# A change to a kernel

A Trainium2 kernel in Tile. Each change is traced through the code before it is run; then its result is given, and at the end why.

## The inputs

From the reference program:

~~~python
D_MODEL = 1024
BATCH = 1
SEQ = 512
DEPTH = 1
HEAD_DIM = D_MODEL // 16
RET_HEADS = 8
NSA_HEADS = 8
NSA_KV_GROUPS = 2
HEADS_PER_GROUP = NSA_HEADS // NSA_KV_GROUPS
RET_WIDTH = RET_HEADS * HEAD_DIM
NSA_WIDTH = NSA_HEADS * HEAD_DIM
MIX_WIDTH = RET_WIDTH + NSA_WIDTH
KV_WIDTH = NSA_KV_GROUPS * HEAD_DIM
RET_CHUNK = 128
RET_ROPE_BASE = 10000.0
NSA_ROPE_BASE = 500000.0
ROPE_DIM = HEAD_DIM // 4
CMP_BLOCK = 32
CMP_STRIDE = 16
CMP_HIDDEN = 256
SLC_BLOCK = 64
SLC_TOPK = 16
WINDOW = 512
NSA_QBLK = 64
NEG = -1e30
BIG = 1e9
EPS = 1e-6
SPLITS = (RET_WIDTH, RET_WIDTH, RET_WIDTH, RET_WIDTH, NSA_WIDTH, 6 * KV_WIDTH, 3 * NSA_HEADS, NSA_WIDTH)
PROJ_WIDTH = sum(SPLITS)
MLA_HEADS = 8
QK_NOPE = 64
QK_ROPE = 32
QK_HEAD = QK_NOPE + QK_ROPE
V_HEAD = 64
Q_LORA = 256
KV_LORA = 128
ROPE_THETA = 10000.0
Q_BLOCK = 128
RWKV_HEADS = 8
RWKV_HEAD = 64
RWKV_DIM = RWKV_HEADS * RWKV_HEAD
DECAY_LORA = 64
AAA_LORA = 64
GATE_LORA = 128
GN_EPS = 64e-5
PEER_HEADS = 8
TOPK = 16
def setup_inputs(seed=0):
    out = dict(first_inputs(seed))
    for name, value in second_inputs(seed + 1).items():
        if name != "x":
            out[name + "_2"] = value
    return out
def setup_inputs(seed=0):
    import zlib
    import numpy as np
    out = dict(_drawn_inputs(seed))
    spreads = {}
    factors = {'g_post': 3.475,
     'cmp_pe_k': 8.0,
     'cmp_w1_k': 3.345,
     'cmp_w2_k': 3.394,
     'cmp_pe_v': 8.0,
     'norm_mix_2': 5.172,
     'q_a_norm_2': 64.0,
     'w_uq_2': 19.383,
     'kv_a_norm_2': 64.0,
     'q_norm_2': 64.0,
     'k_norm_2': 64.0,
     'w_decay_up_2': 64.0,
     'w_aaa_up_2': 3.54,
     'aaa_base_2': 5.076,
     'k_k_2': 64.0,
     'k_a_2': 7.406,
     'r_k_2': 4.053,
     'ln_x_w_2': 64.0,
     'ln_x_b_2': 200.0,
     'norm_ffn_2': 37.6,
     'w_ukv_2': 4.844,
     'w_o_mla_2': 4.837,
     'decay_base_2': 8.0,
     'w_query_2': 8.0,
     'sub_keys1_2': 8.0,
     'sub_keys2_2': 8.0,
     'expert_down_2': 8.0,
     'expert_up_2': 8.0}
    for name, (base, spread) in spreads.items():
        noise = np.random.default_rng([zlib.crc32(name.encode()), seed]).standard_normal(out[name].shape)
        drawn = base * np.exp(spread * noise) if base else spread * noise
        out[name] = __import__('jax').numpy.asarray(drawn.astype(out[name].dtype))
    for name, factor in factors.items():
        out[name] = (out[name] * factor).astype(out[name].dtype)
    return out
~~~

## The kernel

This version passes the check below. Parts that the changes do not touch are left out, as marked.

~~~python
import math
from contextlib import ExitStack, contextmanager
import numpy as np
import concourse.bass as bass
import concourse.bacc as bacc
import concourse.tile as tile
from concourse import mybir
from concourse.bass_utils import run_bass_kernel_spmd
F32 = mybir.dt.float32
F32R = mybir.dt.float32r
BF = mybir.dt.bfloat16
F16 = mybir.dt.float16
# ... lines 13 to 15 left out
OP = mybir.AluOpType
# ... lines 17 to 19 left out
D = 1024
NC8 = 8
TWO_PI = 2.0 * math.pi
def rope_rows(dh, rot, base, tile_rows=128):
    half = rot // 2
    inv = np.power(float(base), -np.arange(half) / half).astype(np.float32)
    col = np.zeros(tile_rows, np.float32)
    perm = np.zeros((tile_rows, tile_rows), np.float32)
    for b in range(0, tile_rows, dh):
        for d in range(rot):
            col[b + d] = inv[d % half]
            if d < half:
                perm[b + d + half, b + d] = -1.0
            else:
                perm[b + d - half, b + d] = 1.0
    return col, perm
def shape_constants():
    c = {}
    c["ident"] = np.eye(128, dtype=np.float32)
    c["ones"] = np.ones((128, 128), np.float32)
# ... lines 40 to 62 left out
    names = ["ident", "ones", "bd1", "bd64", "perm_r", "perm_n", "perm_m", "cmp_bias", "negmask"]
# ... lines 64 to 129 left out
GSC = 32768.0
MG = 3
QP = ((0,0),(1,4000),(2,4000),(3,4000))
TAG = "o"
# ... lines 134 to 136 left out
class Kernel:
# ... lines 138 to 140 left out
    ND = 448
# ... lines 142 to 146 left out
        if self.dbg is not None and name in self.dbg:
            self.nc.sync.dma_start(self.dbg[name], ap)
    def pool(self, stack, name, bufs=1, space=None, side=None):
# ... lines 150 to 157 left out
    def ps(self, shape, name, tag="sm"):
        tag += self.s
        for t in (tag, "sm" + self.s, "pj"):
            if t in self.bank:
                break
        tag = t
        return self.psp.tile(shape, F32, name=name, tag=tag, bufs=self.bank[tag])
    @contextmanager
    def ahead(self, n, pool=None, rk=None, s="c"):
        old = self.s, self.wp, self.rk
        self.s, self.wp, self.rk = s, pool, rk
        with self.tc.high_priority(offset=n + 4000):
            yield
        self.s, self.wp, self.rk = old
# ... lines 172 to 179 left out
            self.nc.tensor.matmul(ps, wl, xh, start=False, stop=(i == n - 1))
    def mm(self, ps, l, r, start=True, stop=True):
        self.nc.tensor.matmul(ps, l, r, start=start, stop=stop)
    def cst(self, name):
        s, e = self.off[name]
        return self.consts[:, s:e]
    def col(self, i):
        s, _ = VEC["cols"]
        return self.vec[:, s + i:s + i + 1]
    def v(self, name):
        s, e = VEC[name]
        return self.vec[:, s:e]
    def sincos(self, pos, inv, sin_out, cos_out, wk):
        nc = self.nc
        ang = wk.tile([128, T], F32, name="ang")
        nc.vector.tensor_scalar(ang, pos, inv, None, op0=OP.mult)
        C1 = 6.28125
        rest = TWO_PI - C1
        C2 = float((np.array([rest], np.float32).view(np.uint32) & np.uint32(0xFFFFF000)).view(np.float32)[0])
        C3 = rest - C2
        M = 12582912.0
        for out, shift, add in ((sin_out, 0.0, 0.0), (cos_out, 0.25, math.pi / 2)):
            k = wk.tile([128, T], F32, name="k")
            nc.vector.tensor_scalar(k, ang, 1.0 / TWO_PI, shift, op0=OP.mult, op1=OP.add)
            nc.vector.tensor_scalar(k, k, M, None, op0=OP.add)
            nc.vector.tensor_scalar(k, k, M, None, op0=OP.subtract)
            r = wk.tile([128, T], F32, name="r")
            nc.vector.scalar_tensor_tensor(r, k, -C1, ang, op0=OP.mult, op1=OP.add)
            nc.vector.scalar_tensor_tensor(r, k, -C2, r, op0=OP.mult, op1=OP.add)
            nc.vector.scalar_tensor_tensor(r, k, -C3, r, op0=OP.mult, op1=OP.add)
            if add:
                nc.vector.tensor_scalar(r, r, add, None, op0=OP.add)
            nc.vector.tensor_scalar(r, r, math.pi, -math.pi, op0=OP.min, op1=OP.max)
            nc.scalar.activation(out, r, AF.Sin)
    def silu_cols(self, src, dst, wk):
        nc = self.nc
        th = wk.tile([128, 8], F32, name="sc_th", bufs=2)
        nc.scalar.activation(th, src, AF.Tanh, scale=0.5)
        t = wk.tile([128, 8], F32, name="sc_t", bufs=2)
        nc.vector.scalar_tensor_tensor(t, th, 1.0, src, op0=OP.add, op1=OP.mult)
        nc.vector.tensor_scalar(dst, t, 0.5, None, op0=OP.mult)
    def ada(self, w, s, b, mod, c0, step, wp, tag="sm", bufs=3, half=None):
        nc = self.nc
        n = 256 if half else 512
        ps = half() if half else self.ps([128, n], "ada_ps", tag)
        for k in range(NC8):
            for j in range(2):
                wt = wp.tile([128, n], F32, name="ada_w", bufs=bufs)
                nc.sync.dma_start(wt, w[k * 128:(k + 1) * 128, c0 + j * step:c0 + j * step + n])
                r = 64 * (k % 2) + 32 * j
                self.mm(ps[r:r + 32, :], s[:, k:k + 1].to_broadcast([128, 32]), wt, k < 2, k >= NC8 - 2)
        row = wp.tile([128, n], F32, name="ada_row")
        nc.scalar.activation(row, ps, AF.Copy)
        pt = half() if half else self.ps([128, n], "ada_pt", "tp")
        for k in range(n // 128):
            nc.tensor.transpose(pt[:, k * 128:(k + 1) * 128], row[:, k * 128:(k + 1) * 128], self.cst("ident"))
        q, d = c0 // 128, step // 128
        cols = lambda t: t[:, q:q + 2 * d].rearrange("p (j k) -> p j k", k=d)[:, :, 0:n // 128]
# ... lines 238 to 243 stand in the diff
        nc = self.nc
        nc.vector.tensor_tensor(t, r, r, op=OP.mult)
        nc.vector.scalar_tensor_tensor(t, t, -0.5, xe, op0=OP.mult, op1=OP.mult)
        nc.vector.scalar_tensor_tensor(r, t, 1.5, r, op0=OP.add, op1=OP.mult)
    def add_up(self, acc, sq):
        if acc is None:
            return sq
        self.nc.vector.tensor_tensor(acc, acc, sq, op=OP.add)
        return acc
    def rms_T(self, sq_chunks, wk, r_out, fine=False):
        nc = self.nc
        n = r_out.shape[1]
        self.ln_exp()
        ps = self.ps([128, n], "rms_ps")
        for i, c in enumerate(sq_chunks):
            self.mm(ps, self.cst("ones"), c, i == 0, i == len(sq_chunks) - 1)
        ln = wk.tile([128, n], F32, name="rms_ln")
        nc.scalar.activation(ln, ps, AF.Ln, bias=self.col(4), scale=1.0 / D)
        nc.scalar.activation(r_out, ln, AF.Exp, scale=-0.5)
        if fine:
            xe = wk.tile([128, n], F32, name="rms_xe")
            nc.vector.tensor_scalar(xe, ps, 1.0 / D, 1e-6, op0=OP.mult, op1=OP.add)
            self.newton(r_out, xe, ln)
    def norm_r(self, xt, wk, fine=False, added=False):
        nc, n = self.nc, xt[0].shape[1]
        sq = []
        for c in range(NC8):
            s = wk.tile([128, n], F32, name="nm_sq" if c or not added else "nm_acc", bufs=3)
            nc.scalar.activation(s, xt[c], AF.Square)
            sq = [self.add_up(sq[0] if sq else None, s)] if added else sq + [s]
        r = wk.tile([128, n], F32, name="nm_r")
        self.rms_T(sq, wk, r, fine)
        return r
    def norm_mod(self, xt, gs, shift, hi, lo, wk, r, cs=range(NC8)):
        nc, n = self.nc, hi.shape[2]
        for c in cs:
            t = wk.tile([128, n], F32, name="nm_t", bufs=3)
            nc.vector.scalar_tensor_tensor(t, xt[c], gs[:, c:c + 1], r, op0=OP.mult, op1=OP.mult)
            nc.scalar.activation(hi[:, c, :], t, AF.Identity, bias=shift[:, c:c + 1])
            nc.vector.scalar_tensor_tensor(lo[:, c, :], t, shift[:, c:c + 1], hi[:, c, :], op0=OP.add, op1=OP.subtract)
    def ring(self, name):
        k, bufs = self.rk
        dt = F32 if name == "w_raw" else F32R
        return self.wp.tile([128, k, 128], dt, name=name + self.s, bufs=bufs[name == "w_raw"])
    def weights(self, bufs):
        self.wx = ExitStack()
        self.wp, self.rk = self.pool(self.wx, "w"), (8, bufs)
    def rings(self):
        return [self.ring(n) for n in ("w_raw", "w_hi", "w_lo")]
    def load(self, w_dram, kc, eng=None):
        w, wh, wl = self.rings()
        self.nc.sync.dma_start(w[:, :kc, :], w_dram)
        self.split(wh[:, :kc, :], wl[:, :kc, :], w[:, :kc, :], eng)
        return wh, wl
    def proj(self, w_dram, hi, lo, kc, out_ps, m=128, eng=None):
        wh, wl = w_dram if isinstance(w_dram, tuple) else self.load(w_dram, kc, eng)
        outs = out_ps if isinstance(out_ps, list) else [out_ps]
        n = hi.shape[2] // len(outs)
        for i, o in enumerate(outs):
            ts = slice(i * n, i * n + n)
# ... lines 304 to 306 left out
        ps = self.ps([128, T], "rope_ps")
        self.mm(ps, perm, q)
        t2 = wk.tile([128, T], F32, name="rope_t2", bufs=2)
        nc.vector.tensor_tensor(t2, ps, S, op=OP.mult)
# ... lines 311 to 313 left out
    def to_tokens(self, src, rows, dst):
        nc = self.nc
        ps = self.ps([128, 4, 128], "tt_ps", "tp")
        for b in range(4):
            nc.tensor.transpose(ps[:, b, :rows], src[:rows, b * 128:(b + 1) * 128], self.cst("ident")[:rows, :rows])
        nc.scalar.activation(dst, ps[:, :, :rows], AF.Copy)
    def attn_head(self, qk, gate, PT, wk):
        nc = self.nc
        for i in range(4):
# ... lines 323 to 340 left out
            for j in range(i + 1):
                nc.tensor.transpose(pt[:, j, :], e[:, j * 128:(j + 1) * 128], self.cst("ident"))
            nc.scalar.activation(PT[:, 0:i + 1, i, :], pt[:, 0:i + 1, :], AF.Copy)
    def setup(self):
# ... lines 345 to 353 left out
        nc.vector.tensor_copy(self.identb, self.cst("ident"))
        self.maskb = p.tile([128, 128], BF, name="maskb")
        nc.vector.tensor_copy(self.maskb, self.cst("negmask"))
        self.mod1 = p.tile([128, 24], F32, name="mod1")
        self.mod2 = p.tile([128, 48], F32, name="mod2")
        self.silu1 = p.tile([128, 8], F32, name="silu1")
        self.silu2 = p.tile([128, 8], F32, name="silu2")
        with self.tc.high_priority(offset=9000):
            self.silu_cols(self.v("c"), self.silu1, p)
        self.silu_cols(self.v("c2"), self.silu2, p)
# ... lines 364 to 366 left out
    def first(self):
        nc, a = self.nc, self.a
        I = self.cst("ident")
        order, idx = w_in_tiles()
        mod = self.mod1
        lo_, hi_, full = slice(0, 64), slice(64, 128), slice(0, 128)
# ... lines 373 to 375 left out
        mix = keep.tile([128, NC8, T], F32, name="mix")
        hid = ExitStack()
        hp = self.pool(hid, "h1")
        hh = hp.tile([128, NC8, T], F32R, name="hh")
        hl = hp.tile([128, NC8, T], F32R, name="hl")
# ... lines 381 to 393 left out
        with self.tc.high_priority(offset=5000):
            x = twk.tile([128, NC8, T], F32, name="x")
            for c in range(0, NC8, 2):
                nc.sync.dma_start(x[:, c:c + 2, :], a["xT"].rearrange("(c p) t -> p c t", p=128)[:, c:c + 2, :])
            xs = [x[:, c, :] for c in range(NC8)]
            r = self.norm_r(xs, twk, True, True)
        with self.tc.high_priority(offset=4000):
            self.ada(a["w_ada"], self.silu1, self.v("b_ada"), mod, 0, 1024, twk, bufs=16)
        loaded = {nm: self.load(a["w_in"][idx[nm]], NC8) for nm in PRE}
        for c0 in (0, 4):
            if c0:
                self.ada(a["w_ada"], self.silu1, self.v("b_ada"), mod, 512, 1024, twk, bufs=16)
            cs = slice(c0, c0 + 4)
            nc.vector.scalar_tensor_tensor(self.gs[0][:, cs], mod[:, 8 + c0:12 + c0], 1.0, self.v("g_pre")[:, cs], op0=OP.add, op1=OP.mult)
            self.norm_mod(xs, self.gs[0], mod[:, 0:8], hh, hl, twk, r, range(c0, c0 + 4))
        tw.close()
        wk = self.pool(hid, "wk1")
        def project(name):
            o = self.ps([128, T], "pj", "pj")
            self.proj(loaded.get(name, a["w_in"][idx[name]]), hh, hl, NC8, o)
            return o
        def raw(name, scale=1.0):
            o = project(name)
            q = wk.tile([128, T], F32, name="q_raw", bufs=3)
            nc.scalar.activation(q, o, AF.Copy, scale=scale)
# ... lines 419 to 439 left out
        for kv, nm in enumerate(("kc", "vc")):
# ... lines 441 to 443 left out
            for g in range(2):
                gr = slice(g * 64, g * 64 + 64)
                for par in range(2):
                    src = o[gr, :].rearrange("p (n m r) -> p r m n", m=8, r=2)
                    for half in range(2):
                        s_ = src[:, par, :, half:half + 31]
                        nc.vector.tensor_tensor(
                            zp[par * 64:par * 64 + 64, g, half * 8:half * 8 + 8, 0:31], s_,
                            pe[gr, kv, par, half * 8:half * 8 + 8].unsqueeze(2).to_broadcast([64, 8, 31]), op=OP.add)
# ... lines 453 to 459 left out
        for i in range(4):
            q = raw(f"nq{i}", 0.125)
            self.rope_T(q, self.cst("perm_n"), *tab["n"], [(nq[:, i, :], full)], wk)
# ... lines 463 to 467 left out
        for c in range(NC8):
            r = slice(c % 4 * 32, c % 4 * 32 + 32)
# ... lines 470 to 476 left out
        nc.scalar.activation(gt, gt, AF.Tanh, scale=0.5)
        nc.vector.tensor_scalar(gt, gt, 1.0, 0.5, op0=OP.add, op1=OP.mult)
        th = cp.tile([128, 256], F32, name="c_th")
        nc.scalar.activation(th, hps, AF.Tanh, scale=0.5)
# ... lines 481 to 486 left out
        nc.scalar.activation(hT, htp, AF.Copy, scale=0.5)
# ... lines 488 to 493 left out
        self.mm(kps2, self.cst("perm_n"), kc)
# ... lines 495 to 500 left out
        for g in range(2):
            gr = slice(g * 64, g * 64 + 64)
# ... lines 503 to 514 left out
        for nm in "sw":
            q = raw("k" + nm)
            self.rope_T(q, self.cst("perm_n"), *tab["n"], [(q, full)], wk)
# ... lines 518 to 521 left out
        cb = self.cst("cmp_bias")
        for b in range(4):
            sc = self.ps([128, 8, 32], "cs")
# ... lines 525 to 542 left out
                                    z_.unsqueeze(3).to_broadcast([128, 4, 2, 32]), op=OP.mult)
            pt = self.ps([128, 2, 128], "c_pt", "tp")
            for g in range(2):
                nc.tensor.transpose(pt[:, g, :], P[:, g].rearrange("p h n -> p (h n)"), I)
            nc.scalar.activation(pct[:, :, b * 128:(b + 1) * 128], pt, AF.Copy)
        for p in range(4):
            o = project(f"ng{p}")
            th = wk.tile([128, T], F32, name="th", bufs=2)
            nc.scalar.activation(th, o, AF.Tanh, scale=0.5)
            nc.vector.scalar_tensor_tensor(mix[:, 4 + p, :], th, 1.0, o, op0=OP.add, op1=OP.mult)
        cx.close()
        tx.close()
        rp = self.pool(ns, "ret")
        np_ = self.pool(ns, "nsa")
        pz.close()
        self.banks(pz, pj=1, sm=2, o=1, smc=2, tpc=1, oc=1)
        n0 = []
        for p in range(4):
            n0.append(self.tc.cur_priority)
            qz = rp.tile([128, 2, T], F32, name="qz", bufs=2)
            nc.gpsimd.memset(qz[hi_, 0, :], 0.0)
            nc.gpsimd.memset(qz[lo_, 1, :], 0.0)
            self.rope_T(raw(f"rq{p}"), self.cst("perm_r"), *tab["r"], [(qz[lo_, 0, :], lo_), (qz[hi_, 1, :], hi_)], wk)
            rk = rp.tile([128, T], F32, name="rk", bufs=2)
            self.rope_T(raw(f"rk{p}"), self.cst("perm_r"), *tab["r"], [(rk, full)], wk)
            rv = rp.tile([128, 4, 128], F32, name="rv", bufs=2)
            self.to_tokens(raw(f"rv{p}"), 128, rv)
            og = project(f"rg{p}")
            th = wk.tile([128, T], F32, name="th", bufs=2)
            nc.scalar.activation(th, og, AF.Tanh, scale=0.5)
            nc.vector.scalar_tensor_tensor(mix[:, p, :], th, 1.0, og, op0=OP.add, op1=OP.mult)
            dec = rp.tile([128, 2, T], F32, name="dec", bufs=2)
            nc.sync.dma_start(dec, a["dec"][:, 2 * p:2 * p + 2, :])
            po = self.ps([128, T], "ret_o", "o")
            for j in range(4):
                n = T - 128 * j
                for par in range(2):
                    sc = self.ps([128, T], "ret_s")
                    self.mm(sc[:, :n], rk[:, j * 128:(j + 1) * 128], qz[:, par, j * 128:])
                    P = rp.tile([128, T], F32, name="ret_P", bufs=3)
                    nc.vector.tensor_tensor(P[:, :n], sc[:, :n], dec[:, par, :n], op=OP.mult)
                    self.mm(po[par * 64:par * 64 + 64, j * 128:], rv[:, j, par * 64:par * 64 + 64], P[:, :n], j == 0, j == 3)
            oc = rp.tile([128, T], F32, name="ln_o")
            nc.scalar.activation(oc, po, AF.Copy)
            mu = self.ps([128, T], "ln_mu")
            self.mm(mu, self.cst("bd64"), oc)
            nc.vector.tensor_tensor(oc, oc, mu, op=OP.subtract)
            sq = rp.tile([128, T], F32, name="ln_sq")
            nc.scalar.activation(sq, oc, AF.Square)
            self.ln_exp()
            var = self.ps([128, T], "ln_var")
            self.mm(var, self.cst("bd64"), sq)
            rs = rp.tile([128, T], F32, name="ln_rs")
            nc.scalar.activation(rs, var, AF.Ln, bias=self.col(5))
            nc.scalar.activation(rs, rs, AF.Exp, scale=-0.5)
            t = rp.tile([128, T], F32, name="ln_t")
            nc.vector.tensor_scalar(sq, var, 1e-5, None, op0=OP.add)
            self.newton(rs, sq, t)
# ... lines 601 to 610 stand in the diff
                po = self.ps([128, T], "nsa_o", "o")
                for g in range(2):
                    h = p + 4 * g
                    gr = slice(g * 64, g * 64 + 64)
                    self.mm(po[gr, :], vcz[:, g, p, :], pct[:, g, :], True, False)
                    for ai, nm in ((1, "s"), (2, "w")):
                        PT = np_.tile([128, 4, 4, 128], F32, name="PT", bufs=2)
                        self.attn_head([(qs[:, h, :], kk[nm][:, g, :]), (qs[gr, h, :], kl[nm][gr, :])], lambda i: gt[:, i, h * 3 + ai:h * 3 + ai + 1], PT, np_)
                        for j in range(4):
                            self.mm(po[gr, j * 128:], vt[nm][:, j, gr], PT[:, j, j:, :], False, ai == 2 and j == 3)
                nc.vector.scalar_tensor_tensor(mix[:, 4 + p, :], po, 0.5, mix[:, 4 + p, :], op0=OP.mult, op1=OP.mult)
        ns.close()
        hid.close()
        self.hx = ExitStack()
        hp = self.pool(self.hx, "h2", side="right")
        self.h2 = [hp.tile([128, NC8, T], F32R, name=n) for n in ("hh2", "hl2")]
        self.x_ctx = ExitStack()
        xp = self.pool(self.x_ctx, "x1", side="right")
        x = self.x = xp.tile([128, NC8, T], F32, name="x1")
        nc.sync.dma_start(x, a["xT"].rearrange("(c p) t -> p c t", p=128))
        ow = ExitStack()
        ms = self.pool(ow, "mixs")
        mixh = ms.tile([128, NC8, T], F32R, name="mixh")
        mixl = ms.tile([128, NC8, T], F32R, name="mixl")
        wa_, wb_, op_ = [self.pool(ow, n) for n in ("ow_a", "ow_b", "ow")]
        cs = (4, 5, 6, 7, 0, 1, 2, 3)
        for c in cs:
            self.split(mixh[:, c, :], mixl[:, c, :], mix[:, c, :])
        W = []
        for m in range(8):
            w = self.ring("w_raw")
            nc.sync.dma_start(w, a["w_out"][m])
            W.append([self.ring(n) if m < 2 else (wa_ if m < 4 else wb_).tile([128, NC8, 128], F32R, name="o" + n, bufs=2 if m < 4 else 4) for n in ("w_hi", "w_lo")])
            self.split(W[m][0], W[m][1], w)
        H2 = T // 2
        y = mix
        for hs in (slice(0, H2), slice(H2, T)):
            sq = []
            for m in range(8):
                o = self.ps([128, H2], "wo", ("smc", "tpc", "smc", "oc")[m % 4])
                self.mm3(o, [(W[m][0][:, c, :], W[m][1][:, c, :], mixh[:, c, hs], mixl[:, c, hs]) for c in cs])
                nc.scalar.activation(y[:, m, hs], o, AF.Copy)
                s_ = op_.tile([128, H2], F32, name="nm_sq" if m else "y_acc", bufs=3 if m else 1)
                nc.scalar.activation(s_, o, AF.Square)
                sq = [self.add_up(sq[0] if sq else None, s_)]
            r = op_.tile([128, H2], F32, name="y_r")
            self.rms_T(sq, op_, r, True)
            for c in range(NC8):
                t = op_.tile([128, H2], F32, name="nm_t", bufs=3)
                nc.vector.scalar_tensor_tensor(t, y[:, c, hs], self.gg[:, c:c + 1], r, op0=OP.mult, op1=OP.mult)
                eng = nc.gpsimd if c % 3 == 2 else nc.vector
                eng.tensor_tensor(x[:, c, hs], x[:, c, hs], t, op=OP.add)
            nc.sync.dma_start(a["x1_d"].rearrange("(c p) t -> p c t", p=128)[:, :, hs], x[:, :, hs])
            xs = [x[:, c, hs] for c in range(NC8)]
            self.norm_mod(xs, self.gs[1], self.mod2[:, 0:8], self.h2[0][:, :, hs], self.h2[1][:, :, hs], op_, self.norm_r(xs, op_))
        _, idx = w_in2_tiles()
        qw = []
        for i, nm in enumerate(("qa0", "qa1", "kva", "kr")):
            w = self.ring("w_raw")
            nc.sync.dma_start(w, a["w_in2"][idx[nm]])
            qw.append([self.ring(n) if i < 2 else wa_.tile([128, NC8, 128], F32R, name="o" + n, bufs=2) for n in ("w_hi", "w_lo")])
# ... lines 672 to 674 left out
        for hs in (slice(0, H2), slice(H2, T)):
            for (wh, wl), o in zip(qw, self.qa):
                self.mm3(o[:, hs], [(wh[:, c, :], wl[:, c, :], hh[:, c, hs], hl[:, c, hs]) for c in range(NC8)])
# ... lines 678 to 682 left out
    def rms_rows(self, chunks, n, g, hi, lo, wk):
        nc = self.nc
        acc = self.ps([128, T], "rr_ps")
        for i, c in enumerate(chunks):
            sq = wk.tile([128, T], F32, name="ut", bufs=4)
            nc.scalar.activation(sq, c, AF.Square)
            self.mm(acc, self.cst("ones"), sq, i == 0, i == len(chunks) - 1)
        self.ln_exp()
        r = wk.tile([128, T], F32, name="rr_r")
        nc.scalar.activation(r, acc, AF.Ln, bias=self.col(4), scale=1.0 / n)
        nc.scalar.activation(r, r, AF.Exp, scale=-0.5)
# ... lines 694 to 697 left out
    def second(self):
        nc, a = self.nc, self.a
        I = self.cst("ident")
        order, idx = w_in2_tiles()
        mod = self.mod2
# ... lines 703 to 705 left out
        def project(name):
            o = self.ps([128, T], "pj", "pj")
            self.proj(a["w_in2"][idx[name]], hh, hl, NC8, o)
# ... lines 709 to 761 left out
        nc.scalar.activation(gd, gd, AF.Tanh, scale=0.5)
# ... lines 763 to 767 left out
        def gates(ms):
            for m in ms:
                o = project(f"gate{m}")
                g = gp.tile([128, T], F32, name="g_t", bufs=2)
                nc.scalar.activation(g, o, AF.Tanh, scale=0.5)
# ... lines 773 to 780 left out
        self.wp = u_
# ... lines 782 to 795 left out
        def sums(src, col, c0, n):
            sq = u_.tile([128, T], F32, name="ut", bufs=4)
            nc.scalar.activation(sq, src, AF.Square)
            for b in range(4):
                self.mm(ms[:, b, col:col + n], sq[:, b * 128:(b + 1) * 128], ind[:, c0:c0 + n])
        qr = [shp.tile([128, T], F32, name=f"qa{r}") for r in range(2)]
        up_q = [(qf[:, 2 * p, :], 2 * p, 0, 2) for p in range(4)] + [(qr[r], 8 + 4 * r, 2, 4) for r in range(2)]
        for i, (dst, col, c0, n) in enumerate(up_q):
# ... lines 804 to 806 left out
            sums(o, col, c0, n)
# ... lines 808 to 816 left out
        for b in range(4):
            o = self.ps([128, T], "pj", "pj")
            bl = slice(b * 128, (b + 1) * 128)
# ... lines 820 to 826 left out
        nc.scalar.activation(y0, y0, AF.Exp, scale=-0.5)
# ... lines 828 to 842 left out
        pe, lo64, hi64 = slice(64, 96), slice(0, 64), slice(64, 128)
# ... lines 844 to 847 left out
        def rope_pe(src, e, g):
# ... lines 849 to 851 left out
            self.mm(p2, self.cst("perm_m"), src)
# ... lines 853 to 859 left out
        for p in range(4):
# ... lines 861 to 866 left out
            for h in (2 * p, 2 * p + 1):
                r, j = divmod(h, 4)
                jr = slice(32 * j, 32 * j + 32)
# ... lines 870 to 878 left out
        BE = self.pool(gx, "be", side="right").tile([128, 4, T], F32, name="BE")
        gates(range(self.G1, self.G2))
        px = ExitStack()
        with self.ahead(self.tc.cur_priority - n0, s="d"):
            rp = self.pool(px, "rwp")
            w_dd = rp.tile([128, 2, T], F32, name="w_dd")
            nc.sync.dma_start(w_dd, a["w_dd"])
            w_gu = rp.tile([128, T], F32, name="w_gu")
            nc.sync.dma_start(w_gu, a["w_gu"])
            H2 = T // 2
            smask = rp.tile([128, H2], F32, name="smask")
            nc.gpsimd.memset(smask, 1.0)
            nc.gpsimd.memset(smask[:, 0:H2:64], 0.0)
            c1 = rp.tile([128, 12], F32, name="c1")
# ... lines 893 to 898 left out
            for p in range(4):
                sq = rp.tile([128, T], F32, name="k_sq", bufs=1)
                nc.scalar.activation(sq, KA[:, p, :], AF.Square, scale=self.v("k_k")[:, p:p + 1])
                z = self.ps([128, T], "z", "sm")
                self.mm(z, self.cst("bd1"), sq)
# ... lines 904 to 906 left out
            nc.scalar.activation(NR, NR, AF.Exp, scale=-0.5)
            for p in range(4):
                cs = slice(p * 128, (p + 1) * 128)
                for q in range(2):
                    hs = slice(q * H2, (q + 1) * H2)
                    tl = lambda name: rp.tile([128, H2], F32, name=name, bufs=2)
# ... lines 913 to 915 left out
                    self.mm(z[:, 0], w_dd[:, 0, cs], wa[:, hs])
                    self.mm(z[:, 1], w_dd[:, 1, cs], wa[:, hs])
                    L = tl("L")
                    nc.scalar.activation(L, z[:, 0], AF.Tanh, scale=0.5, bias=c1[:, p:p + 1])
                    A_ = tl("A_")
                    nc.scalar.activation(A_, z[:, 1], AF.Tanh, scale=0.5, bias=c1[:, 4 + p:5 + p])
# ... lines 922 to 925 left out
                    nc.scalar.activation(P, LL, AF.Exp, scale=-CD)
                    iP = tl("iP")
                    nc.scalar.activation(iP, LL, AF.Exp, scale=CD)
                    nc.vector.tensor_scalar(A_, A_, 1.0, 0.5, op0=OP.add, op1=OP.mult)
                    z = self.ps([128, H2], "z", "sm")
                    self.mm(z, w_gu[:, cs], gd[:, hs])
# ... lines 932 to 934 left out
                    nc.vector.scalar_tensor_tensor(kk, k, self.v("k_k")[:, p:p + 1], NR[:, p, hs], op0=OP.mult, op1=OP.mult)
                    nc.vector.tensor_tensor(al[:, :, 1:], ch_(kk)[:, :, 1:], ch_(P)[:, :, :63], op=OP.mult)
                    nc.vector.tensor_copy(al[:, :, 0:1], ch_(kk)[:, :, 0:1])
                    nc.vector.tensor_copy(PC[:, p, 4 * q:4 * q + 4], ch_(P)[:, :, 63])
                    nc.vector.tensor_tensor(kk, kk, A_, op=OP.mult)
                    nc.vector.tensor_tensor(BE[:, p, hs], kk, iP, op=OP.mult)
                    nc.scalar.activation(A_, A_, AF.Identity, scale=self.v("k_a")[:, p:p + 1], bias=c1[:, 8 + p:9 + p])
                    nc.vector.tensor_tensor(k, k, A_, op=OP.mult)
                    sq = tl("sq")
                    nc.vector.scalar_tensor_tensor(sq, r, self.v("r_k")[:, p:p + 1], k, op0=OP.mult, op1=OP.mult)
                    nc.vector.tensor_tensor(k, k, iP, op=OP.mult)
                    z = self.ps([128, H2], "z", "sm")
                    self.mm(z, self.cst("bd1"), sq)
                    gb = rp.tile([128, 2, H2], F32, name="gb", bufs=2)
                    nc.scalar.activation(gb[:, 0], g_, AF.Copy, scale=self.v("ln_x_w")[:, p:p + 1])
                    nc.vector.tensor_tensor(gb[:, 1], z, v, op=OP.mult)
                    nc.vector.scalar_tensor_tensor(gb[:, 1], gb[:, 1], self.v("ln_x_b")[:, p:p + 1], g_, op0=OP.add, op1=OP.mult)
                    nc.sync.dma_start(a["gb_d"][p, :, :, hs], gb)
                    nc.vector.tensor_tensor(r, r, P, op=OP.mult)
        ax = ExitStack()
        with self.ahead(self.tc.cur_priority - n0):
            at = self.pool(ax, "mla_at")
            for p in range(4):
                po = self.ps([128, T], "mla_o", "o")
                for par in range(2):
                    h = 2 * p + par
                    PT = at.tile([128, 4, 4, 128], F32, name="PT", bufs=2)
                    self.attn_head([(qf[0:96, h, :], kf[0:96, h, :])], None, PT, at)
                    for j in range(4):
                        self.mm(po[par * 64:par * 64 + 64, j * 128:], vt[:, j, h * 64:(h + 1) * 64], PT[:, j, j:, :],
                                j == 0, j == 3)
                nc.scalar.activation(qf[:, 2 * p, :], po, AF.Copy)
        ax.close()
        px.close()
        ox = ExitStack()
        keep = self.pool(ox, "o2", side="right")
        oh = keep.tile([128, 4, T], F32R, name="oh")
        ol = keep.tile([128, 4, T], F32R, name="ol")
        for p in range(4):
            self.split(oh[:, p, :], ol[:, p, :], qf[:, 2 * p, :])
        ml.close()
        wax.close()
        pz.close()
        self.banks(pz, pj=1)
        bank = self.ps([128, 2, 256], "pj2", "pj")
        turn = [0]
        def half():
            turn[0] ^= 1
            return bank[:, turn[0], :]
        fp = self.pool(ox, "meet", side="right")
        for m in range(8):
            g = gp.tile([128, T], F32, name="g_t", bufs=2)
            nc.sync.dma_start(g, a["gate_d"][m])
            os = [half() for _ in range(2)]
            self.proj(a["w_o_mla"][m], oh, ol, 4, os)
            for i, o in enumerate(os):
                t = g[:, 256 * i:256 * i + 256]
# ... lines 992 to 999 stand in the diff
        nc.vector.tensor_scalar(gh, mod[:, 16:24], 0.5, None, op0=OP.mult)
        x2 = [t[:, i, :] for t in (V, KA) for i in range(4)]
        def meet(t0):
            ts = slice(t0, t0 + 256)
            for m in range(8):
                o2 = half()
                if m % 2 == 0:
                    w, wh, wl = self.rings()
                    nc.sync.dma_start(w.rearrange("p (m c) k -> p m c k", m=2), a["w_o_rwkv"][m:m + 2].rearrange("m p c k -> p m c k"))
                    self.split(wh, wl, w, nc.gpsimd if t0 else None)
                c0 = m % 2 * 4
                self.mm3(o2, [(wh[:, c0 + c, :], wl[:, c0 + c, :], oh[:, c, ts], ol[:, c, ts]) for c in range(4)])
                g = fp.tile([128, 2, 256], F32, name="m_g", bufs=MG)
                nc.sync.dma_start(g[:, 0, :], a["gate_d"][8 + m][:, ts])
                nc.sync.dma_start(g[:, 1, :], a["om_d"][m][:, ts])
                nc.vector.scalar_tensor_tensor(g[:, 0, :], g[:, 0, :], 1.0, o2, op0=OP.add, op1=OP.mult)
                nc.vector.tensor_tensor(g[:, 0, :], g[:, 0, :], g[:, 1, :], op=OP.add)
                self.split(hh[:, m, ts], hl[:, m, ts], g[:, 0, :])
            yield
            for m in range(8):
                if m == MS:
                    yield
                x = x2[m][:, ts]
                nc.sync.dma_start(x, a["x1_d"][m * 128:(m + 1) * 128, ts])
                o = half()
                self.proj(a["w_out2"][m], hh[:, :, ts], hl[:, :, ts], NC8, o, eng=nc.gpsimd if t0 and m in PL else None)
                nc.vector.scalar_tensor_tensor(x, o, gh[:, m:m + 1], x, op0=OP.mult, op1=OP.add)
                nc.sync.dma_start(a["x2_d"][m * 128:(m + 1) * 128, ts], x)
        first = self.ahead(self.tc.cur_priority - n0)
        first.__enter__()
        pz2 = ExitStack()
        beside = self.bank, self.psp
        self.banks(pz2, ac=3, bc=3, sc=1)
        core = self.bank, self.psp
        Y = AR[:, :, 0, :]
        cx = ExitStack()
        cp = self.pool(cx, "core")
        cq = self.pool(cx, "state")
        rwc = cp.tile([128, 8, 128], F32, name="rwc")
        nc.sync.dma_start(rwc, a["rwc"])
        mk = lambda i, n: rwc[:, i, :].unsqueeze(1).to_broadcast([128, n, 128])
        Ib = I.unsqueeze(1).to_broadcast([128, 4, 128])
        S = None
        for b in range(4):
            bl = slice(b * 128, (b + 1) * 128)
            GT = cq.tile([128, 4, 2, 64], F32, name="GT", bufs=2)
            HH = cq.tile([128, 4, 2, 64], F32, name="HH", bufs=2)
            for hf in range(2):
                ab = "ab"[hf]
                pr = slice(2 * hf, 2 * hf + 2)
                pcb = PC[:, pr, 2 * b:2 * b + 2].unsqueeze(3).to_broadcast([128, 2, 2, 64])
                c4 = lambda t: t.rearrange("p a (c s) -> p a c s", s=64)
                Bp = cp.tile([128, 2, 128], F32, name="Bp", bufs=1)
                nc.vector.tensor_tensor(c4(Bp), c4(BE[:, pr, bl]), pcb, op=OP.mult)
                Kp = cp.tile([128, 2, 128], F32, name="Kp", bufs=1)
                nc.vector.tensor_tensor(c4(Kp), c4(KA[:, pr, bl]), pcb, op=OP.mult)
                AN = cp.tile([128, 4, 128], F32, name="AN", bufs=2)
                tok = cp.tile([128, 3, 4, 64], F32, name="tok", bufs=2)
# ... lines 1058 to 1067 left out
                for q in range(2):
                    p = 2 * hf + q
                    for par in range(2):
                        gr = slice(par * 64, par * 64 + 64)
# ... lines 1072 to 1082 left out
                nc.scalar.activation(AN[:, :, 64:128], nv, AF.Copy, scale=-1.0)
# ... lines 1084 to 1122 left out
                for h in range(4):
                    q, par = divmod(h, 2)
                    gr = slice(par * 64, par * 64 + 64)
# ... lines 1126 to 1130 left out
                for c in range(2):
                    cr = slice(c * 64, c * 64 + 64)
                    o = self.ps([128, 2, 2, 64], "gh", ab)
                    for h in range(4):
                        q, par = divmod(h, 2)
                        gr = slice(par * 64, par * 64 + 64)
# ... lines 1137 to 1139 left out
                    nc.scalar.activation(GT[:, pr, c], o[:, 0], AF.Copy, scale=-1.0)
                    nc.scalar.activation(HH[:, pr, c], o[:, 1], AF.Copy)
            for c in range(2):
                tc_ = slice(b * 128 + c * 64, b * 128 + c * 64 + 64)
# ... lines 1144 to 1147 left out
                else:
                    o = self.ps([128, 2, 4, 64], "ss", "s")
                    for h in range(8):
                        p, par = divmod(h, 2)
                        gr = slice(par * 64, par * 64 + 64)
# ... lines 1153 to 1163 left out
            for ps_ in ((slice(0, 4),) if b < 3 else (slice(0, 2), slice(2, 4))):
# ... lines 1165 to 1167 left out
                self.mm(mu_, self.cst("bd64"), Yb)
# ... lines 1169 to 1172 left out
                self.mm(var, self.cst("bd64"), sq)
                rs = sq
                nc.scalar.activation(rs, var, AF.Ln, bias=self.col(6))
                nc.scalar.activation(rs, rs, AF.Exp, scale=-0.5)
# ... lines 1177 to 1203 left out
        half = lambda: self.ps([128, 256], "pj2", "pj")
        for _ in more:
            pass
        for ts in (slice(0, 256), slice(256, T)):
            xs = [t[:, ts] for t in x2]
            self.norm_mod(xs, self.gs[2], mod[:, 24:32], hh[:, :, ts], hl[:, :, ts], np_, self.norm_r(xs, np_, added=True))
# ... lines 1210 to 1214 left out
    def third(self):
        nc, a = self.nc, self.a
        mod = self.mod2
        I = self.cst("ident")
# ... lines 1219 to 1235 left out
        dn = [p.tile([128, D], F32, name=f"dn{i}") for i in range(8)]
        up = [p.tile([128, D], F32, name=f"up{i}") for i in range(14)]
        htok = p.tile([128, 4, D], F32, name="htok")
# ... lines 1239 to 1252 left out
        def dot(g, b, out):
            junk = kp.tile([128, D], F32, name="junk")
            nc.vector.scalar_tensor_tensor(junk, g, 1.0, htok[:, b, :], op0=OP.mult, op1=OP.mult, accum_out=out)
        for h in range(8):
            VI = []
            for half in range(2):
                o = self.ps([128, T], "pj", "pj")
                self.proj(a["w_query"][2 * h + half], hh, hl, NC8, o)
# ... lines 1261 to 1263 left out
                for b in range(4):
                    self.mm(sp[:, b, :], q[:, b * 128:(b + 1) * 128], sk[:, half, :])
                s_ = kp.tile([128, 4, 128], F32, name="s3", bufs=2)
                nc.scalar.activation(s_, sp, AF.Copy)
                v = VA[:, 2 * h + half]
                ix = kp.tile([128, 4, 8], U32, name=f"ix{half}", bufs=2)
# ... lines 1270 to 1272 left out
                fi = kp.tile([128, 4, 8], F32, name=f"fi{half}", bufs=2)
                if half == 0:
# ... lines 1275 to 1279 left out
            if h == 0:
                for b in range(4):
                    for c0 in (0, 4):
                        o = self.ps([128, 4, 128], "ht", "sm")
                        for c in range(4):
                            for i, t in enumerate((hh, hl)):
                                self.mm(o[:, c, :], t[:, c0 + c, b * 128:(b + 1) * 128].bitcast(F32), I, i == 0, i == 1)
                        nc.scalar.activation(htok[:, b, c0 * 128:c0 * 128 + 512], o.rearrange("p c t -> p (c t)"), AF.Copy)
# ... lines 1288 to 1322 left out
        for b in range(4):
            for k in range(SL):
                junk = kp.tile([128, D], F32, name="junk")[:, 0:8 * NCD]
# ... lines 1326 to 1348 left out
        self.mm(fps, self.cst("ones"), fl[:, 3:4])
        odd = self.res.tile([128, 1], I32, name="odd")
        nc.vector.tensor_copy(odd, fps)
        for b in range(4):
            bl = slice(b * 128, (b + 1) * 128)
            x = kp.tile([128, NC8, 128], F32, name="x_o", bufs=2)
# ... lines 1355 to 1357 left out
            for k in range(n):
# ... lines 1359 to 1361 left out
                nc.scalar.activation(dg, I, AF.Copy, scale=w)
                for c_ in range(NC8):
                    self.mm(ys[c_ // 4][:, c_ % 4, :], g[:, c_ * 128:(c_ + 1) * 128], dg, k == 0 and c_ % 4 == 0, k == n - 1 and c_ % 4 == 3)
            for c_ in range(NC8):
                nc.vector.scalar_tensor_tensor(x[:, c_, :], ys[c_ // 4][:, c_ % 4, :], mod[:, 40 + c_:41 + c_], x[:, c_, :],
# ... lines 1367 to 1375 left out
    def general(self, pz):
        nc, a = self.nc, self.a
        self.weights((2, 5))
        KS, ND = self.KS, self.ND
        NG = T - ND
        NJ = 128 * NG // 128
        mod = self.mod2
        I = self.cst("ident")
# ... lines 1384 to 1386 left out
        def acts(i, out, eng=None):
            o = self.ps([128, ND], "A", "pj")
            self.proj(a["ed"][i], hh[:, :, 0:ND], hl[:, :, 0:ND], NC8, o, eng=eng)
# ... lines 1390 to 1395 left out
        rp = self.pool(rx, "route")
        ap = self.pool(rx, "aside")
        self.banks(pz, pj=2, pjc=2, smc=3, tpc=1)
        sk = rp.tile([128, 2, 128], F32, name="sk")
        nc.sync.dma_start(sk, a["sub_keys"])
        iota = rp.tile([128, 128], F32, name="iota")
# ... lines 1402 to 1410 left out
        kp = self.wp = self.pool(kx, "topk")
        EV = rp.tile([128, 4, 8, 16], F32, name="EV")
        EI = rp.tile([128, 4, 8, 16], F32, name="EI")
        GR = ((0, 1, 16), (1, 1, 8), (2, 2, 5), (4, 4, 3), (8, 8, 1))
        NCD = 54
        for h in range(8):
            VI = []
            for half in range(2):
                o = self.ps([128, T], "pj", "pj")
                self.proj(a["w_query"][2 * h + half], hh, hl, NC8, [o[:, 0:256], o[:, 256:T]] if h == 0 else o, eng=nc.gpsimd)
# ... lines 1421 to 1423 left out
                for b in range(4):
                    self.mm(sp[:, b, :], q[:, b * 128:(b + 1) * 128], sk[:, half, :])
                s_ = kp.tile([128, 4, 128], F32, name="s3", bufs=2)
                nc.scalar.activation(s_, sp, AF.Copy)
                v = kp.tile([128, 4, 16], F32, name=f"v{half}", bufs=2)
                ix = kp.tile([128, 4, 16], U32, name=f"ix{half}", bufs=2)
# ... lines 1430 to 1436 left out
                fi = kp.tile([128, 4, 16], F32, name=f"fi{half}", bufs=2)
                nc.vector.tensor_copy(fi, ix)
                if half == 0:
# ... lines 1440 to 1479 left out
        for s_ in range(2):
            js = slice(384 + s_ * NJ, 384 + (s_ + 1) * NJ)
# ... lines 1482 to 1492 left out
        for nm, src in (("i1", f1), ("i2", f2), ("gt", gx.rearrange("p b k -> p (b k)"))):
# ... lines 1494 to 1496 left out
            t = rp.tile([128, T], F32, name="t_" + nm)
            nc.scalar.activation(t, tp.rearrange("p b t -> p (b t)"), AF.Copy, scale=GSC if nm == "gt" else 1.0)
            TT.append(t)
        gh = rp.tile([128, T], F16, name="gh")
        nc.vector.tensor_copy(gh, TT[2])
        gr = rp.tile([128, T], F32, name="gr")
# ... lines 1503 to 1506 left out
        iota16 = rp.tile([128, 128], F16, name="iota16")
# ... lines 1508 to 1512 left out
        for t0, TB in [(ND - ND % 128, ND % 128)] * (ND % 128 > 0) + [(t, 128) for t in range(0, ND - 127, 128)]:
            stage = [gp.tile([128, 64, 128], F32, name="stage", bufs=3)[:, :, 0:TB] for _ in range(2)]
            for q in range(0, TB, 4):
                o = self.ps([128, 4, 128], "G", "sm")
                for j in range(4):
# ... lines 1518 to 1523 left out
                    if t % 10 in ASH:
                        nc.scalar.activation(o2l, o2h, AF.Copy, scale=gr[:, t:t + 1])
# ... lines 1526 to 1529 left out
                for s_ in range(2):
                    nc.scalar.activation(stage[s_][:, :, q:q + 4], o[:, :, 64 * s_:64 * s_ + 64].rearrange("p t i -> p i t"), AF.Copy,
                                         scale=1.0 / GSC)
# ... lines 1533 to 1540 left out
        for c in range(NC8):
# ... lines 1542 to 1551 left out
        yt = xp.tile([128, D], F32, name="yt")
        nc.gpsimd.memset(yt, 0.0)
        def gather(table, j):
            g = xp.tile([128, D], F32, name="v3", bufs=4)
# ... lines 1556 to 1570 left out
        acc = xp.tile([128, NC8, ND], F32, name="acc")
# ... lines 1572 to 1575 left out
        for g0 in range(0, 128, GS):
            grp = []
            for i in order[g0:g0 + GS]:
# ... lines 1579 to 1585 left out
                v = xp.tile([128, D], F32, name="v3", bufs=4)
                nc.sync.dma_start(v, a["eu"][i * 128:(i + 1) * 128, :])
                vh = xp.tile([128, D], F32R, name="vh", bufs=6)
                vl = xp.tile([128, D], F32R, name="vl", bufs=6)
# ... lines 1590 to 1597 left out
            if g0 + 2 * GS == 128:
                for _ in steps:
                    pass
                yps = self.ps([128, NC8, NG], "yt_ps", "sm")
                for c in range(NC8):
                    self.mm(yps[:, c, :], yt[:, c * 128:(c + 1) * 128], pair)
                yT = xp.tile([128, NC8, NG], F32, name="yT")
                nc.scalar.activation(yT, yps, AF.Copy)
            for c in range(NC8):
                cs = slice(c * 128, (c + 1) * 128)
                o = self.ps([128, ND], "out", ("o" if c % 2 else "sm"))
                self.mm3(o, [(vh[:, cs], vl[:, cs], ph, pl) for vh, vl, ph, pl in grp])
                if g0 == 0:
                    nc.scalar.activation(acc[:, c, :], o, AF.Copy)
                else:
                    nc.vector.tensor_tensor(acc[:, c, :], acc[:, c, :], o, op=OP.add)
                if g0 + GS == 128:
                    x = xp.tile([128, T], F32, name="x_out", bufs=4)
                    nc.sync.dma_start(x, a["x2_d"][cs, :])
                    gate = mod[:, 40 + c:41 + c]
                    nc.vector.scalar_tensor_tensor(x[:, ND:T], yT[:, c, :], gate, x[:, ND:T], op0=OP.mult, op1=OP.add)
                    nc.vector.scalar_tensor_tensor(x[:, 0:ND], acc[:, c, :], gate, x[:, 0:ND], op0=OP.mult, op1=OP.add)
                    nc.sync.dma_start(a["out"][cs, :], x)
# ... lines 1621 to 1641 left out
def pack_vecs(inp, cols):
# ... lines 1643 to 1652 left out
    add("b_ada", inp["b_ada"])
# ... lines 1654 to 1656 left out
    add("b_ada2", inp["b_ada_2"])
# ... lines 1658 to 1667 left out
def layout(inputs):
# ... lines 1669 to 1673 left out
    d["w_ada"] = g["w_ada"][0]
# ... lines 1675 to 1688 left out
    d["w_ada2"] = g["w_ada_2"][0]
# ... lines 1690 to 1713 left out
def scratch(nc, aps):
    for name, shape in (("x1_d", (D, T)), ("x2_d", (D, T)), ("gb_d", (4, 128, 2, T)),
                        ("gate_d", (16, 128, T)), ("om_d", (8, 128, T)), ("g_d", (128, 128, Kernel.ND)), ("ga_d", (Kernel.KS, 128, Kernel.ND))):
        aps[name] = nc.dram_tensor(name, shape, F32).ap()
def kernel(**inputs):
# ... lines 1719 to 1723 left out
    aps["out"] = nc.dram_tensor("out_T", (D, T), F32, kind="ExternalOutput").ap()
# ... lines 1725 to 1732 left out
    return np.ascontiguousarray(r.results[0]["out_T"].T).reshape(1, T, D)
~~~

## The check

Each version is built for the chip and then run in the instruction-level simulator with its race detector on. The run must end, and the outputs must be finite and agree with the reference within bounds. A version can fail by a data race, a semaphore race, a deadlock, NaN or inf, wrong values, a read of memory that it has not written, or a refusal by the build. The simulator fills memory that was never written with NaN and refuses most reads of bytes that still belong to an earlier tile. Tile gives a tile its slot at its first write; tiles of one tag take their slots in the order in which the code first writes them, while other ready work may be reordered; a deadlock over slots is found when the kernel is built.

## Change 1, to the kernel above

~~~diff
--- before.py
+++ after.py
@@ -238,6 +238,21 @@
         pt = pt.rearrange("p (k r x) -> p r k x", r=4, x=32)[:, :, :, 0]
         nc.vector.tensor_tensor(cols(mod), pt[:, 0:2], cols(b), op=OP.add)
         nc.vector.tensor_tensor(cols(mod), pt[:, 2:4], cols(mod), op=OP.add)
+    def ada_rows(self, w, s, b, mod, c0, wp, out):
+        nc = self.nc
+        acc = wp.tile([128, D], F32, name="ada_acc")
+        for k in range(NC8):
+            for q in (0, 512):
+                wt = wp.tile([128, 512], F32, name="ada_w", bufs=2)
+                nc.sync.dma_start(wt, w[k * 128:(k + 1) * 128, c0 + q:c0 + q + 512])
+                t = acc[:, q:q + 512]
+                nc.scalar.activation(wt if k else t, wt, AF.Copy, scale=s[:, k:k + 1])
+                if k:
+                    nc.gpsimd.tensor_tensor(t, t, wt, op=OP.add)
+        for j in range(NC8):
+            self.mm(out[:, j:j + 1], acc[:, j * 128:(j + 1) * 128], self.cst("ones")[:, 0:1])
+        cs = slice(c0 // 128, c0 // 128 + NC8)
+        nc.vector.tensor_tensor(mod[:, cs], out, b[:, cs], op=OP.add)
     def ln_exp(self):
         self.tc.keep_in_program_order(self.nc.scalar.preload_act_table_set("natural_log_exp_and_others"))
     def newton(self, r, xe, t):
@@ -601,10 +616,10 @@
             nc.vector.scalar_tensor_tensor(t, oc, 0.5, rs, op0=OP.mult, op1=OP.mult)
             nc.vector.tensor_tensor(mix[:, p, :], t, mix[:, p, :], op=OP.mult)
             if p == 0:
-                self.ada(a["w_ada"], self.silu1, self.v("b_ada"), mod, 2048, 512, rp, TAG)
+                self.ada_rows(a["w_ada"], self.silu1, self.v("b_ada"), mod, 2048, rp, self.ps([128, NC8], "ada_ps", TAG))
                 nc.vector.tensor_tensor(self.gg, mod[:, 16:24], self.v("g_post"), op=OP.mult)
             elif p < 3:
-                self.ada(a["w_ada2"], self.silu2, self.v("b_ada2"), self.mod2, (p - 1) * 1024, 512, rp, TAG)
+                self.ada_rows(a["w_ada2"], self.silu2, self.v("b_ada2"), self.mod2, (p - 1) * 1024, rp, self.ps([128, NC8], "ada_ps", TAG))
         nc.vector.scalar_tensor_tensor(self.gs[1], self.mod2[:, 8:16], 1.0, self.v("norm_mix"), op0=OP.add, op1=OP.mult)
         for p in range(4):
             with self.ahead(self.tc.cur_priority - n0[QP[p][0]] - QP[p][1]):
@@ -992,8 +1007,7 @@
                 nc.vector.scalar_tensor_tensor(t, t, 1.0, o, op0=OP.add, op1=OP.mult)
             nc.sync.dma_start(a["om_d"][m], g)
             if m % 2:
-                for q in range(0, 1024, 512):
-                    self.ada(a["w_ada2"], self.silu2, self.v("b_ada2"), mod, 2048 + m // 2 * 1024 + q, 256, fp, bufs=6, half=half)
+                self.ada_rows(a["w_ada2"], self.silu2, self.v("b_ada2"), mod, 2048 + m // 2 * 1024, fp, half()[:, 0:NC8])
         gates(range(self.G2, 16))
         nc.vector.scalar_tensor_tensor(self.gs[2], mod[:, 32:40], 1.0, self.v("norm_ffn"), op0=OP.add, op1=OP.mult)
         gh = fp.tile([128, 8], F32, name="gh2")
~~~

### Trace

1. The diff by hunk.
 - Hunk 1 adds `ada_rows`. Per call it uses SBUF tags `ada_acc` [128, 1024] F32 (default one slot) and `ada_w` [128, 512] F32 with two slots, eight one-column matmuls into a PSUM view `out`, and a write of eight columns of `mod`.
 - Hunk 2 makes three calls in `first`, with pool `rp` and a PSUM tile [128, 8] under `TAG` = "o". The `ada_pt` transposes go.
 - Hunk 3 makes four calls in `second`, with pool `fp` and `half()[:, 0:NC8]` of the `pj2` bank, in place of eight `ada` calls that took two halves each.

2. Arithmetic. Trip k=0 loads `w[0:128, c0:c0+512]` and writes `t = acc[:, 0:512]` as wt times `s[:, 0:1]`. Then q=512 fills `acc[:, 512:1024]`. Trip k=3 loads rows 384:512, scales wt in place by `s[:, 3:4]`, and adds it into t. Trip k=7 ends with rows 896:1024. So acc[p, c] is the sum over k of w[128k+p, c0+c]·s[p, k]. The old matmul contracted the same `s[:, k:k+1]` with the same rows, so the pairing holds. Matmul j has stationary `acc[:, 128j:128j+128]` and moving `ones[:, 0:1]`. Under lhsT.T @ rhs it gives out[m, j] = sum over p of acc[p, 128j+m], which is column c0+128j+m. That is the layout `mod` wants.

3. Do the columns covered equal the removed ones? In `first` the old call had c0=2048, step=512, n=512, so it covered 2048:3072 and wrote mod[:, 16:24]. The new `cs` is slice(16, 24). For p=1 and p=2, c0 is 0 and 1024, giving mod2 columns 0:8 and 8:16. In `second`, m=1, 3, 5, 7 give c0=2048, 3072, 4096, 5120, hence 16:24, 24:32, 32:40, 40:48. The last ends at the 48 columns of `mod2`. The old inner q=0, 512 pairs covered the same ranges. The bias is read as `b[:, cs]`, indexed as in `cols(b)`. No column is lost.

4. First writes. With k=0 the ACT output is `t`, for q=0 and then q=512, so all 4096 bytes of acc are written before `nc.gpsimd.tensor_tensor(t, t, wt, op=OP.add)` at k=1 reads them. `wt` is filled whole by its DMA. The vector op reads eight columns of `out`, and j=0..7 write exactly those eight. No NaN enters.

5. Operand legality. The GpSimd add has t and wt, both SBUF. `nc.scalar.activation(wt if k else t, wt, AF.Copy, scale=s[:, k:k+1])` has a [128,1] scale; the kernel uses that form in `activation(dg, I, AF.Copy, scale=w)`. The final vector op has one PSUM input, `out`, and one SBUF input, `b`; the Trainium skill's PSUM page allows one PSUM tensor input. A one-column moving operand also appears in `self.mm(fps, self.cst("ones"), fl[:, 3:4])`. The output is F32, starts at partition 0, and fits one bank.

6. Could two `ada_w` slots race? k=0: q=0 takes slot 0 and q=512 slot 1. At k=1 the DMA for q=0 needs slot 0, whose only readers are ACT instructions. From k=1 on, readers are ACT and then GpSimd, and the next DMA must follow the GpSimd add. Every access is to a pool tile, so Tile generates these waits. The in-place ACT write of wt is followed by a GpSimd read, a tracked cross-engine pair. Successive GpSimd adds into t are accesses to one pool tile too, so Tile generates waits for them as well.

7. Could the slots form a cycle? Call 2 in `rp` first writes `ada_acc` only after the eight matmuls of call 1 release it. Those matmuls need call 1's adds, which need call 1's wt tiles; these come earlier in tag order. Call 2's DMAs may fill both wt slots early, but they hold nothing call 1 still needs. The graph points forwards only.

8. PSUM tag "o" in `first`. `po` named `ret_o` is read by `nc.scalar.activation(oc, po, AF.Copy)`, well before the ada block. `ada_ps` is created as an argument, but its first write is matmul j=0. The next `ret_o` follows in code. Sequence: ret_o(0), ada(0), ret_o(1), ada(1), ret_o(2), ada(2), ret_o(3). Ada(0) depends on weights and `silu1`, ada(1) and ada(2) on `silu2`; none depends on a later retention head. The `nsa_o` tiles are under `ahead`, whose s="c" selects "oc". No cycle over this slot.

9. Does `start=True` on every column spoil a neighbour? The PSUM page says it clears bits over the whole bank, not data. Column 0 is complete (start and stop both true) before column 1 starts, so losing its bit does not matter. Nothing accumulates onto it later.

10. The `bank` case is sharper, since the two halves share a bank. `os` starts from turn 0 and takes halves 1, 0 at m=0 and 1, 0 at m=1. `half()` for ada at m=1 takes half 1. At m=2, `os` takes 0, 1. The old code toggled four times per odd m and this toggles once, so parity changes. `for i, o in enumerate(os)` derives the output columns from i, not from the half, so values hold. Can a start clear an open `proj` group? `proj` finishes before `ada_rows` emits its matmuls, and the Tile pairing of two TensorE instructions in one bank keeps queue order. PSUM writes land in issue order. Readers of the earlier half 1 are ordered before the new write by Tile's dependency on that tile.

11. Space. In `rp`, old: 3·2048 + 2048 = 8192 bytes. New: 4096 + 2·2048 = 8192. In `fp`, old: 6·1024 + 1024 = 7168; new: 4096 + 4096 = 8192, a growth of 1024 bytes per partition. The pools beside `fp` are partly left out, so the total cannot be formed. This is a residual risk, not a finding.

12. Removed waits. The old transposes, `ada_row` and the `ada_pt` tile go together with their readers, and nothing else names them. `self.gg`, `gs[1]`, `gh` and `gs[2]` read `mod` columns now written by one vector op each, tracked through the tile.

13. Weighing. No printed line gives a fault. The riskiest new access is the matmul group into half of the shared `pj2` bank, closed by start and stop both true per column and by the completed `proj` before it. The 1 KiB growth in `fp` is the main remaining doubt. The forecast is a pass.

Verdict before the run: it passes the check (chance of passing: 82 in 100).

### Result

The version passed the check. It also gave the right result on a Trainium2 chip.

## Why change 1 passed

A near version was refused by the build:

~~~text
ValueError: I-1410: Engine Pool is invalid for TensorScalarPtr instruction. Must be DVE. A scalar_tensor_tensor runs only on the Vector engine (DVE), and the compiler refuses the program. Use nc.vector.scalar_tensor_tensor
  line 1741, in kernel: k.first()
  line 618, in first: self.ada_rows(a["w_ada"], self.silu1, self.v("b_ada"), mod, 2048, rp, self.ps([128, NC8], "ada_ps", TAG))
  line 250, in ada_rows: nc.gpsimd.scalar_tensor_tensor(acc, wt, s[:, k:k + 1], acc, op0=OP.mult, op1=OP.add)
~~~

From that version to this one:

~~~diff
--- before.py
+++ after.py
@@ -241,12 +241,13 @@
     def ada_rows(self, w, s, b, mod, c0, wp, out):
         nc = self.nc
-        acc = wp.tile([128, D], F32, name="ada_acc", bufs=2)
+        acc = wp.tile([128, D], F32, name="ada_acc")
         for k in range(NC8):
-            wt = wp.tile([128, D], F32, name="ada_w", bufs=3)
-            nc.sync.dma_start(wt, w[k * 128:(k + 1) * 128, c0:c0 + D])
-            if k == 0:
-                nc.gpsimd.tensor_scalar(acc, wt, s[:, k:k + 1], None, op0=OP.mult)
-            else:
-                nc.gpsimd.scalar_tensor_tensor(acc, wt, s[:, k:k + 1], acc, op0=OP.mult, op1=OP.add)
+            for q in (0, 512):
+                wt = wp.tile([128, 512], F32, name="ada_w", bufs=2)
+                nc.sync.dma_start(wt, w[k * 128:(k + 1) * 128, c0 + q:c0 + q + 512])
+                t = acc[:, q:q + 512]
+                nc.scalar.activation(wt if k else t, wt, AF.Copy, scale=s[:, k:k + 1])
+                if k:
+                    nc.gpsimd.tensor_tensor(t, t, wt, op=OP.add)
         for j in range(NC8):
             self.mm(out[:, j:j + 1], acc[:, j * 128:(j + 1) * 128], self.cst("ones")[:, 0:1])
~~~

The place most easily broken is the accumulate on the Pool engine. The near version fused scale and add in `nc.gpsimd.scalar_tensor_tensor(acc, wt, s[:, k:k + 1], acc, ...)`. The build refused it with I-1410: "Engine Pool is invalid for TensorScalarPtr instruction. Must be DVE."

The rule is in the message: a `scalar_tensor_tensor` runs only on the Vector engine. The innermost line of the message's traceback is that call; the other two lines are its callers. It does not mention the near version's `nc.gpsimd.tensor_scalar`.

This version splits the work. `nc.scalar.activation(wt if k else t, wt, AF.Copy, scale=s[:, k:k + 1])` applies the [128,1] scale on ScalarE, which the skill says takes a per-partition scale operand. `nc.gpsimd.tensor_tensor(t, t, wt, op=OP.add)` then adds two SBUF tensors. The skill describes a `TENSOR_TENSOR` add on GPSIMD, and the kernel already issues one through `eng = nc.gpsimd if c % 3 == 2 else nc.vector`.

The new PSUM group also holds: each column's matmul has start and stop both true, so the bank-wide clearing of bits by the next column touches no unfinished sum. In `second` the projection's matmuls have all been issued before the group begins.

The trace in hindsight. The result bears out the reasoning. Step 5 decided it, though only in part: it tested that the GpSimd operands lie in SBUF and that the scale form is in use, but never asked whether the Pool engine takes the opcode, which is what the near version got wrong. Steps 2 and 3 gave the right mapping, steps 9 and 10 the PSUM argument. Step 12 says too much with "nothing else names them": `ada` stays for the calls with `twk` and still names `ada_row` and "tp"; only the tiles of the removed calls go, which does no harm. The pass settles step 11's doubt: 1024 bytes more in `fp` do fit. Step 11 rested on pools that are left out.

To carry over. When a fused scale-and-add is moved to the Pool engine, check that the engine accepts the instruction itself as well as its operands: `scalar_tensor_tensor` is refused there, while a ScalarE scaled copy followed by a GpSimd `tensor_tensor` on SBUF passes.
